# A change to a kernel

A Trainium2 kernel in raw Bass. Each change is traced through the code before it is run; then its result is given, and at the end why.

## The inputs

From the reference program:

~~~python
D_MODEL = 2048
BATCH = 1
SEQ = 256
DEPTH = 2
GRID_W = 64
D_MIX = D_MODEL
N_MIXERS = 4
D_GROUP = D_MIX // N_MIXERS
HEAD_DIM = 64
N_NA_HEADS = D_GROUP // HEAD_DIM
N_RET_HEADS = D_GROUP // HEAD_DIM
N_FFT_GROUPS = 4
FFT_GROUP_DIM = D_GROUP // N_FFT_GROUPS
NA_KH_MAX = 8
NA_KW = 16
RET_CHUNK = 128
CONV_WIDTH = 31
ROPE_BASE = 10000.0
EPS = 1e-6
N_IN_PIECES = 13
D_IN = N_IN_PIECES * D_GROUP
CTX_LEN = 256
N_MIXERS_2 = 2
N_POOL_LAYERS = (DEPTH + N_MIXERS_2 - 1) // N_MIXERS_2
N_MLA_LAYERS = DEPTH // N_MIXERS_2
POOL_WIDTH = D_MODEL
POOL_GROUPS = 4
POOL_GROUP_DIM = POOL_WIDTH // POOL_GROUPS
POOL_WINDOWS = (2, 4, 8, 16)
MLA_HEADS = 16
Q_LORA_RANK = 512
KV_LORA_RANK = 512
QK_NOPE_DIM = 128
QK_ROPE_DIM = 64
V_HEAD_DIM = 128
MLA_WIDTH = MLA_HEADS * V_HEAD_DIM
MLA_IN_WIDTH = Q_LORA_RANK + KV_LORA_RANK + QK_ROPE_DIM + MLA_WIDTH
MLA_SCALE = (QK_NOPE_DIM + QK_ROPE_DIM) ** -0.5
Q_BLOCK = 128
NORM_EPS = 1e-6
_drawn_inputs = setup_inputs
def setup_inputs(seed=0):
    out = dict(first_inputs(seed))
    for name, value in second_inputs(seed + 1).items():
        if name != "x":
            out[name + "_2"] = value
    return out
def setup_inputs(seed=0):
    import zlib
    import numpy as np
    out = dict(_drawn_inputs(seed))
    spreads = {}
    factors = {'norm_g': 8.0,
     'b_ada': 5.537,
     'na_rel_bias': 8.0,
     'conv_b': 8.0,
     'conv_ln_g': 8.0,
     'conv_ln_b': 8.0,
     'final_g': 29.602,
     'ada_b_2': 11.691,
     'pool_b_grp_2': 42.521,
     'mla_q_norm_2': 10.513,
     'post_norm_2': 3.232,
     'pool_scale_2': 4.172,
     'mla_kv_norm_2': 3.258}
    for name, (base, spread) in spreads.items():
        noise = np.random.default_rng([zlib.crc32(name.encode()), seed]).standard_normal(out[name].shape)
        drawn = base * np.exp(spread * noise) if base else spread * noise
        out[name] = __import__('jax').numpy.asarray(drawn.astype(out[name].dtype))
    for name, factor in factors.items():
        out[name] = (out[name] * factor).astype(out[name].dtype)
    return out
~~~

## The kernel

This version passes the check below. Parts that the changes do not touch are left out, as marked.

~~~python
from contextlib import ExitStack
import numpy as np
import concourse.bass as bass
from concourse import mybir
F32 = mybir.dt.float32
F32R = mybir.dt.float32r
ALU = mybir.AluOpType
ACT = mybir.ActivationFunctionType
AX_X = mybir.AxisListType.X
ds = bass.ds
P = 128
D = 2048
KT = D // P
SEQ = 256
TT = SEQ // P
DEPTH = 2
GRP = 512
NCH = GRP // P
# ... lines 19 to 28 left out
RING = 4
SLOT_K = 2
# ... lines 31 to 71 left out
ALL = SEQ + CTX
AT = ALL // P
# ... lines 74 to 76 left out
NOPE, ROPE, VD = 128, 64, 128
# ... lines 78 to 150 left out
def program(nc, x, w_in, w_small, w_out, ada_w, cols_d, rel_d, tab_d, ctx_in, pool_in, pool_grp, pool_out, mla_in,
# ... lines 152 to 154 left out
    with ExitStack() as ctx:
        def sb(name, shape, dt=F32, where=None):
            return (where or ctx).enter_context(nc.sbuf_tensor(name, shape, dt))
        def sem(name):
            return ctx.enter_context(nc.semaphore(name))
# ... lines 160 to 165 left out
        lgam = sb("lgam", [P, 32])
        mod = sb("mod", [P, 2, 48])
        csil = sb("csil", [P, 3, 16])
# ... lines 169 to 180 stand in the diff
        rq = sb("rq", [P, NCH * SEQ], where=phase_a)
        rk = sb("rk", [P, NCH * SEQ], where=phase_a)
        rv = sb("rv", [P, TT * GRP], where=phase_a)
        rsw = sb("rsw", [P, NCH * SEQ], where=phase_a)
        slab = sb("slab", [P, HEADS * 6 * GRID_W], where=phase_a)
        bm = sb("bm", [P, 6 * GRID_W], where=phase_a)
        sp_ = sb("sp_", [P, 2, TT * SEQ], where=phase_a)
        ptr = sb("ptr", [P, 2, TT * SEQ], where=phase_a)
        dec = sb("dec", [P, TT * SEQ], where=phase_a)
        gt = sb("gt", [P, NCH * SEQ], where=phase_a)
        yh = sb("yh", [P, NCH * SEQ], F32R, where=phase_a)
        yl = sb("yl", [P, NCH * SEQ], F32R, where=phase_a)
# ... lines 193 to 207 stand in the diff
        cqh = sb("cqh", [P, NCH, SEQ], F32R)
        cql = sb("cql", [P, NCH, SEQ], F32R)
        vb = sb("vb", [P, 2, AT * 2 * VD])
        krf = sb("krf", [P, ALL])
        rtab = sb("rtab", [P, 2 * SEQ + 2 * P])
# ... lines 213 to 217 left out
            return cols[:, a:a + n]
        def cu(name, i=0, n=1):
            return cur[:, CUR[name][0] + i:CUR[name][0] + i + n]
        csil_f = csil[:, :, :].rearrange("p c k -> p (c k)")
        ident = tb("ident")
        x2 = xs[:, :].rearrange("p (t n) -> p t n", t=TT)
        o = xs[:, :].rearrange("p (k t) -> p k t", k=KT)
        chunks = lambda a: a[:, :].rearrange("p (c t) -> p c t", c=NCH)
        tiles = lambda a: a[:, :].rearrange("p (c t) -> p c t", c=TT)
        fx, nv_, rv_ = tiles(rsw), tiles(nv), tiles(rv)
        uv = nq[:, :].rearrange("p (r n) -> p r n", r=2)
        rp = nk[:, :].rearrange("p (r n) -> p r n", r=2)
        u = slab[:, 0:NCH * PADDED].rearrange("p (c t) -> p c t", c=NCH)
        yc = slab[:, NCH * PADDED:NCH * PADDED + NCH * SEQ].rearrange("p (c t) -> p c t", c=NCH)
        slab_v = slab[:, :].rearrange("p (h e c) -> p h e c", h=HEADS, e=6)
# ... lines 233 to 238 stand in the diff
        def bc(a, n):
            return a.unsqueeze(1).broadcast_to([P, n, a.shape[1]])
        x4 = xb[:, :].rearrange("p (t n) -> p t n", t=AT)
        ob = xb[:, :].rearrange("p (k t) -> p k t", k=KT)
        om = xb[:, 0:KT * SEQ].rearrange("p (k t) -> p k t", k=KT)
        free_ = xb[:, KT * SEQ:2 * KT * SEQ]
# ... lines 245 to 247 left out
        ckvr = vb[:, :, :].rearrange("p a n -> p (a n)").rearrange("p (c t) -> p c t", c=NCH)
# ... lines 249 to 253 left out
        rope_c, rope_s, rope_w = rtab[:, 0:SEQ], rtab[:, SEQ:2 * SEQ], rtab[:, 2 * SEQ:2 * SEQ + P]
        idm = rtab[:, 2 * SEQ + P:2 * SEQ + 2 * P]
# ... lines 256 to 261 stand in the diff
            hl_ = [a[:, r, 0:SLOT_K * UQ_W].rearrange("p (k n) -> p k n", k=SLOT_K) for a in (wh, wl)]
            for a, z in ((0, NOPE), (NOPE, NOPE + ROPE)):
                yield (raw[:, :, :, a:z],
                       *(t[:, :, 2 * a:2 * z].rearrange("p k (h n) -> p k h n", h=2) for t in hl_))
        ps = ctx.enter_context(nc.psum_tensor("ps", [P, 8, 512], F32))
        def bank(i, n=1):
            return ps[:, i:i + n, :].rearrange("p b n -> p (b n)")
        w_landed = [sem(f"w_landed{r}") for r in range(RING)]
        w_hi, w_lo, w_used = sem("w_hi"), sem("w_lo"), sem("w_used")
        ada_landed = [sem(f"ada_landed{r}") for r in range(ADA_RING)]
        early_bufs = (nq, nk, nv, rq, rk, rv, rsw, gt)
        early_landed = [sem(f"early_landed{r}") for r in range(len(early_bufs))]
        ada_used = sem("ada_used")
        ada_cols = sem("ada_cols")
        ada_read = sem("ada_read")
        consts_in, x_in, slab_in = sem("consts_in"), sem("x_in"), sem("slab_in")
        set_up = sem("set_up")
        csil_ok = sem("csil_ok")
        dch = sem("dch")
        ach = sem("ach")
        ssq_ok, var_ok, std_ok, rstd_ok, xn_ok = (sem(n) for n in ("ssq_ok", "var_ok", "std_ok", "rstd_ok", "xn_ok"))
        xT_ps, ht_ok, h_hi, h_lo = sem("xT_ps"), sem("ht_ok"), sem("h_hi"), sem("h_lo")
        piece_out = sem("piece_out")
        piece_fin = sem("piece_fin")
        na_scores, na_biased, na_exp, na_probs = (sem("na_" + n) for n in ("scores", "biased", "exp", "probs"))
        na_turned, na_pt, na_pv, na_out = (sem("na_" + n) for n in ("turned", "pt", "pv", "out"))
        rt_lag, rt_dec, rt_scores, rt_p = (sem("rt_" + n) for n in ("lag", "dec", "scores", "p"))
        rt_pv, rt_out, rt_sq, rt_ssq, rt_var, rt_std, rt_done = (
            sem("rt_" + n) for n in ("pv", "out", "sq", "ssq", "var", "std", "done"))
        ft_uv, ft_uv_sb, ft_y, ft_hi, ft_lo = (sem("ft_" + n) for n in ("uv", "uv_sb", "y", "hi", "lo"))
        cv_y, cv_mean, cv_d, cv_sq, cv_var, cv_v, cv_std, cv_n, cv_s, cv_lo = (
            sem("cv_" + n) for n in ("y", "mean", "d", "sq", "var_ps", "v", "std", "n", "s", "lo"))
        cv_hi, cv_tap = sem("cv_hi"), sem("cv_tap")
        small_ok, small_mul = sem("small_ok"), sem("small_mul")
        o_hi, o_lo = sem("o_hi"), sem("o_lo")
        x_back = sem("x_back")
# ... lines 298 to 311 stand in the diff
            sem("a_" + n) for n in ("s", "max", "exp", "p", "T", "pt", "pv", "o", "q", "k", "sw", "rope"))
        y_copied = sem("y_copied")
        p_sc2, a_m1, a_r, a_r1 = sem("p_sc2"), sem("a_m1"), sem("a_r"), sem("a_r1")
# ... lines 315 to 337 left out
        def _(sp):
# ... lines 339 to 345 left out
            with sp.Fori(0, DEPTH) as l:
                for g, (kind, at, s) in enumerate(layer_slots()):
# ... lines 348 to 355 left out
                    dst = w_raw[:, g % RING, :].rearrange("p (o k n) -> p o k n", k=SLOT_K, o=1)
# ... lines 357 to 362 left out
            def load(g, src, width=512, k=SLOT_K):
                sp.wait_ge(w_lo, g + 1)
                dst = w_raw[:, g % RING, 0:k * width].rearrange("p (k n) -> p k n", k=k)
# ... lines 366 to 376 left out
            for kind, i, n, _ in MLA_STAGES:
                for s in range(n):
                    k = slice(SLOT_K * s, SLOT_K * s + SLOT_K)
                    if kind == "kr":
                        sp.wait_ge(w_lo, g + 1)
                        dst = w_raw[:, g % RING, :].rearrange("p (k h n) -> p k h n", k=8, h=2)
# ... lines 383 to 390 left out
            with sp.Fori(0, PAIRS) as p:
                for i in range(4):
# ... lines 393 to 396 left out
                    dst = w_raw[:, r, 0:SLOT_K * w].rearrange("p (k n) -> p k n", k=SLOT_K)
# ... lines 398 to 404 left out
        def _(pool):
# ... lines 406 to 424 left out
            pool.wait_ge(stored, 16)
            for l in range(DEPTH):
# ... lines 427 to 435 left out
                def x_out(q):
                    pool.wait_ge(res_ok, l * 4 + q + 1)
                    a = slice(q * GRP, (q + 1) * GRP)
                    pool.dma_start(save_t[:, :, a], x2[:, :, a]).then_inc(stored, 16)
                for i in range(6 * ADA_SLOTS):
                    if i == ADA_FIRST[OUT_STEP + 1] + ADA_RING:
                        pool.wait_ge(o_lo, l * 8 + 8)
                        pool.wait_ge(stored, 16 + 64 * l)
                        pool.dma_start(x2, save_t).then_inc(x_back, 16)
# ... lines 445 to 447 left out
                    lay, piece = (l, 4 + j) if j < 2 else (l + 1, j - 2)
                    n = 4 * ADA_SLOTS + l * 6 * ADA_SLOTS + i
# ... lines 450 to 469 stand in the diff
                a = slice(q * GRP, (q + 1) * GRP)
# ... lines 471 to 486 stand in the diff
                pe.matmul(dst, ah, bh, start=start, stop=False, skip_group_check=True)
                pe.matmul(dst, al, bh, start=False, stop=False, skip_group_check=True)
                return pe.matmul(dst, ah, bl, start=False, stop=stop, skip_group_check=True)
            def slot(g, count, turned, bank0, k0, first, last, act_h, act_l):
                r = g % RING
                pe.wait_ge(w_lo, count + RING + 1)
                for kk in range(SLOT_K):
                    a, z = first and kk == 0, last and kk == SLOT_K - 1
                    k = k0 + kk
# ... lines 496 to 507 left out
            def ada_columns(n, bank_=7):
                pe.wait_ge(ada_used, (n + 1) * ADA_SLOTS + ADA_RING)
                if not (isinstance(n, int) and n == 0):
                    pe.wait_ge(ada_read, n)
# ... lines 512 to 521 left out
            with pe.Fori(0, DEPTH) as l:
                pe.wait_ge(xn_ok, l + 1)
                for n in range(8):
                    if n == 0:
                        pe.wait_ge(ada_read, l * 6 + 4)
# ... lines 527 to 534 stand in the diff
                    h = t - NA0 - 2
                    if 0 <= h < HEADS:
# ... lines 537 to 667 left out
                for q in range(4):
                    pe.wait_ge(dg_ok, l * 4 + q + 1)
                    if q:
                        pe.wait_ge(row_ok, l * 4 + q)
                    pe.wait_ge(ada_read, l * 6 + ada_made[0])
# ... lines 673 to 677 left out
                    else:
                        pe.wait_ge(res_ok, l * 4 + q - 1)
                    for i in range(BLK):
                        g = (OUT_STEP + 2 * q) * RING + i
                        s = OUT_ORDER[i]
                        if i == RING and OUT_STEP + 2 * q + 1 in ADA_END:
                            mixers(OUT_STEP + 2 * q + 1)
# ... lines 685 to 691 stand in the diff
                pe.matmul(ps[:, 7, :], ones[:, :], diag, start=True, stop=True).then_inc(row_ps, 1)
            def turn_x(n):
                pe.wait_ge(b_xn, n + 1)
                for k in range(KT):
# ... lines 696 to 703 stand in the diff
                pe.wait_ge(w_lo, g + RING + 1)
                for kk in range(SLOT_K):
                    a, z = first and kk == 0, last and kk == SLOT_K - 1
                    for j in range(chunks_):
                        w = slice(kk * 512 + j * P, kk * 512 + (j + 1) * P)
                        b, c = bank0 + j // per, (j % per) * n
                        mm = mm3(ps[:, b, c:c + n], wh[:, r, w], wl[:, r, w], ah[:, k0 + kk, 0:n], al[:, k0 + kk, 0:n],
# ... lines 711 to 724 left out
            for kind, i, n, _ in POOL_STAGES:
                if kind == "u" and i == 0:
                    pe.wait_ge(b_ht, KT - 4)
# ... lines 728 to 751 left out
                else:
                    pe.wait_ge(p_y, i - 1)
                    if i == 2:
                        ada_columns(20, 0)
                        pe.wait_ge(ada_read, 21)
                for s in range(n):
# ... lines 758 to 767 left out
                    else:
                        if i == 0:
                            pe.wait_ge(p_olo, s + 1)
                        slot_N(g, 4 * (i % 2), k0, s == 0, s == n - 1, bh, bl, AT)
# ... lines 772 to 774 left out
            for q in range(4):
                pe.wait_ge(t_dg, q + 1)
                pe.wait_ge(p_y, 4)
                if q:
                    pe.wait_ge(t_row, q)
# ... lines 780 to 786 stand in the diff
                    pe.wait_ge(b_ht, KT + KT - 4)
                elif kind == "cq":
                    pe.wait_ge(b_ht, KT + KT)
                elif kind == "kr":
                    ada_columns(22)
                    pe.wait_ge(ada_read, 23)
# ... lines 793 to 931 left out
            for q in range(4):
                pe.wait_ge(t_dg, 4 + q + 1)
                pe.wait_ge(a_o, MLA_HEADS)
                if q:
                    pe.wait_ge(t_row, 4 + q)
                pe.matmul(ps[:, 0, :], ones[:, :], dgm, start=True, stop=True).then_inc(t_ps, 1)
        @block.scalar
        def _(act):
            made = [0]
            def link(ins):
                made[0] += 1
                ins.then_inc(ach, 1)
                act.wait_ge(ach, made[0])
# ... lines 945 to 947 left out
            for i, n in enumerate(("c", "c2", "cctx")):
                link(act.activation(csil[:, i, :], cl(n, 0, 16), ACT.Silu))
            link(act.activation(small[:, 0:32], cl("logit", 0, 32), ACT.Abs))
            act.activation(small[:, 0:32], small[:, 0:32], ACT.Exp, scale=-1.0).then_inc(csil_ok, 1)
            def his(t, base, turn):
                for i in range(RING):
                    g = t * RING + i
                    act.wait_ge(w_landed[g % RING], turn * 16 + (t + 1) * 16)
                    act.wait_ge(w_used, base + g + 1)
                    act.activation(wh[:, g % RING, :], w_raw[:, g % RING, :], ACT.Copy).then_inc(w_hi, 1)
# ... lines 958 to 975 stand in the diff
                                   ACT.Copy).then_inc(h_hi, 1)
                def pieces_out(t):
                    p = t // 2 - 1
                    name = NAMES[p]
                    src = bank(2 * (p % 2), 2)
                    if name in ("na_q", "na_k", "na_v", "ret_v", "fft_x"):
                        dst = {"na_q": nq, "na_k": nk, "na_v": nv, "ret_v": rv, "fft_x": rsw}[name][:, :]
# ... lines 983 to 985 left out
                        act.activation(dst, src, ACT.Copy, scale=sc).then_inc(piece_out, 1)
                    elif name in ("ret_q", "ret_k"):
                        dst = rq if name == "ret_q" else rk
# ... lines 989 to 992 left out
                        for b in range(4):
                            c = b ^ 1
                            ins = act.activation(rsw[32 * b:32 * b + 32, :], src[32 * c:32 * c + 32, :], ACT.Copy,
                                                 scale=sc)
                        ins.then_inc(piece_out, 1)
                    elif name == "cv_a":
                        act.activation(u[:, :, HALO:HALO + SEQ], src.rearrange("p (c t) -> p c t", c=NCH),
                                       ACT.Copy).then_inc(piece_out, 1)
# ... lines 1001 to 1012 left out
                def mixers(t):
# ... lines 1014 to 1019 stand in the diff
                        act.wait_ge(na_turned, l * HEADS + h + 1)
                        if h >= 2:
                            act.wait_ge(na_pv, l * HEADS + h - 1)
                        act.activation(ptr[:, h % 2, :], ps[:, 5, :], ACT.Copy).then_inc(na_pt, 1)
                    h = t - NA0
                    if 0 <= h < HEADS:
                        act.wait_ge(na_biased, l * HEADS + h + 1)
                        for i in range(TT):
                            s = sp_[:, h % 2, i * SEQ:(i + 1) * SEQ]
                            ins = act.activation(s, s, ACT.Exp, bias=small[:, 46 + i:47 + i],
                                                 accum_out=small[:, 48 + i:49 + i])
# ... lines 1031 to 1036 left out
                    if 0 <= h < HEADS and h % 2:
                        act.wait_ge(rt_out, l * 4 + h // 2 + 1)
                        act.activation(sq_t, o[:, 8 + h // 2, :], ACT.Square).then_inc(rt_sq, 1)
# ... lines 1040 to 1049 left out
                    if t == LN0:
                        act.wait_ge(cv_d, l + 1)
                        act.activation(gt[:, :], yc.rearrange("p c t -> p (c t)"), ACT.Square).then_inc(cv_sq, 1)
                    if t == LN0 + 1:
                        rsqrt_std(cv_v, l + 1, ln_t, cv_std)
                        act.wait_ge(cv_n, l + 1)
                        for c in range(NCH):
                            g_, b_ = cu("ln_g", c), cu("ln_b", c)
                            act.activation(yc[:, c, :], yc[:, c, :], ACT.Silu, bias=b_, scale=g_).then_inc(cv_s, 1)
                        act.wait_ge(cv_s, l * NCH + 4)
                        act.activation(sh[:, :], yc.rearrange("p c t -> p (c t)"), ACT.Copy).then_inc(cv_hi, 1)
                for t in range(STEPS):
# ... lines 1062 to 1065 left out
                    if t in (SMALL_STEP, SMALL_STEP + 1):
                        for i in range(4):
# ... lines 1068 to 1073 left out
                            act.activation(hh[:, k:k + 2, :], o[:, k:k + 2, :], ACT.Copy).then_inc(o_hi, 1)
                    if t >= OUT_STEP and (t - OUT_STEP) % 2 == 0:
                        q = (t - OUT_STEP) // 2
                        act.wait_ge(row_ps, l * 4 + q + 1)
# ... lines 1078 to 1114 stand in the diff
                                   ACT.Copy).then_inc(b_hi, 1)
            def y_out(n, src, dst, t0, q, tiles_):
                act.activation(dst, src, ACT.Copy).then_inc(y_copied, 1)
                act.wait_ge(y_copied, n + 1)
                for t in range(tiles_):
                    ins = act.activation(src[:, t, :], src[:, t, :], ACT.Square,
# ... lines 1121 to 1128 stand in the diff
                    if i:
                        act.wait_ge(p_ps, 4 * i)
                    act.activation(ub[:, :, :], bank4(0, 4), ACT.Copy).then_inc(p_u, 1)
                elif kind == "grp":
# ... lines 1133 to 1138 stand in the diff
                        if s == 6:
                            act.wait_ge(p_grp, 16)
                        elif s == 0:
                            act.wait_ge(p_grp, 12)
                        act.activation(bh[:, 2 * s:2 * s + 2, :], ob[:, 2 * s:2 * s + 2, :], ACT.Copy).then_inc(p_ohi, 1)
                elif kind == "out":
                    q = i - 1
                    act.wait_ge(p_olo, 8)
                    y_out(q, bank4(4 * (q % 2), 4), x4[:, :, q * GRP:(q + 1) * GRP], 24, q, AT)
# ... lines 1148 to 1156 left out
            def tail(n, q, width, row_, off):
                act.wait_ge(t_ps, n + q + 1)
                if q:
                    act.wait_ge(t_mul, off + q * width)
                act.activation(row_, bank(4, 2) if width == 4 else ps[:, 0, :], ACT.Copy).then_inc(t_row, 1)
# ... lines 1162 to 1168 stand in the diff
                    act.activation(ckvr, bank4(0, 4), ACT.Copy).then_inc(m_out, 1)
                    act.wait_ge(m_out, 1)
                    act.activation(sqb, ckvr, ACT.Square).then_inc(m_sq, 1)
                elif kind == "kr":
                    act.wait_ge(w_used, KR0 + RING)
                    act.activation(cqr, bank(4, 2).rearrange("p (c t) -> p c t", c=NCH), ACT.Copy).then_inc(m_out, 1)
                    rsqrt_std(m_var, 1, rs_t, m_std)
                    act.wait_ge(m_out, 2)
                    act.activation(sqb[:, :, 0:SEQ], cqr, ACT.Square).then_inc(m_sq, 1)
                    act.wait_ge(m_n, 1)
                    act.activation(kvh[:, :, :], ckvr, ACT.Copy).then_inc(m_hi, 1)
                elif kind == "g" and i == 0:
                    act.activation(krr, ps[:, 6, :], ACT.Copy).then_inc(m_out, 1)
                    rsqrt_std(m_var, 2, rs_t[:, 0:SEQ], m_std)
                    act.wait_ge(m_n, 2)
# ... lines 1184 to 1189 stand in the diff
                for s in range(n):
                    hi(g, n16=1 + landed_twice(g))
# ... lines 1192 to 1196 left out
            def his_pair(p, which):
                for i in which:
# ... lines 1199 to 1202 left out
                    if i >= 2:
                        act.activation(wh[:, r, :], w_raw[:, r, :], ACT.Copy).then_inc(w_hi, 1)
# ... lines 1205 to 1208 left out
            def q_out(p, b):
                act.wait_ge(w_used, p * 4 + (PAIR0 + 2 + RING))
                act.activation(qm[:, b, :], bank(0, 2)[:, 0:768], ACT.Copy).then_inc(a_q, 1)
            def kv_out(p, b):
                act.wait_ge(w_used, p * 4 + (PAIR0 + 4 + RING))
                act.activation(km[:, b, :], bank(4, 2), ACT.Copy)
                act.activation(vb[:, b, :], bank(6, 2), ACT.Copy).then_inc(a_k, 1)
# ... lines 1216 to 1275 left out
        def _(dve):
            made = [0]
            def link(ins):
                made[0] += 1
                ins.then_inc(dch, 1)
                dve.wait_ge(dch, made[0])
            def ada_slot(buf, landed, land, k, vecs, c0):
                dve.wait_ge(landed, land)
                for v in range(vecs):
# ... lines 1285 to 1287 left out
                    else:
                        ins = dve.scalar_tensor_tensor(ada_acc[:, v, :], buf, c, ada_acc[:, v, :],
                                                       ALU.mult, ALU.add)
                ins.then_inc(ada_used, 1)
            def ada_result(n, kind, half, bias, norm, bank_=7):
# ... lines 1293 to 1295 left out
                ins = dve.tensor_tensor(m, src, bc(bias, 2), ALU.add)
# ... lines 1297 to 1327 left out
            def residual(l, q):
                dve.wait_ge(w_used, l * SLOTS_A + (OUT_STEP + 2 * q + 2) * RING + RING)
                dve.wait_ge(row_ok, l * 4 + q + 1)
                if q == 0:
                    dve.wait_ge(x_back, l * 16 + 16)
                y = bank(2 * (q % 2), 2).rearrange("p (t n) -> p t n", t=TT)
                g_ = gt[:, :].rearrange("p (t n) -> p t n", t=TT)
                if q:
                    dve.wait_ge(res_ok, l * 4 + q)
                dve.tensor_tensor(g_, y, bc(row, TT), ALU.mult).then_inc(gated, 1)
                dve.wait_ge(gated, l * 4 + q + 1)
                m = x2[:, :, q * GRP:(q + 1) * GRP]
                dve.tensor_tensor(m, m, g_, ALU.add).then_inc(res_ok, 1)
            def lo(t, i, base):
                g = t * RING + i
                dve.wait_ge(w_hi, base + g + 1)
# ... lines 1344 to 1350 stand in the diff
            def diag_row(n, src):
                for j in range(4):
                    ins = dve.tensor_scalar(diag[:, j * P:(j + 1) * P], ident, src[:, j:j + 1], None, ALU.mult)
                ins.then_inc(dg_ok, 1)
# ... lines 1355 to 1360 stand in the diff
                    else:
                        v_ = lgam[:, ds(l * per, n)] if name == "lgam" else csil_f[:, ds(l * per, n)]
# ... lines 1363 to 1365 left out
                for n in range(9):
                    if n < 8:
# ... lines 1368 to 1370 left out
                        for kk in range(2):
# ... lines 1372 to 1381 left out
                def rotate(a, n):
                    a = chunks(a)
                    w_ = chunks(rsw)
                    dve.tensor_tensor(a, a, bc(tb("rot_cos"), NCH), ALU.mult).then_inc(rot, 1)
# ... lines 1386 to 1412 left out
                def convolve(first, last):
                    for i in range(first, last):
# ... lines 1415 to 1422 left out
                        else:
                            dve.wait_ge(cv_tap, l * (TAPS * NCH) + i - NCH + 1)
                            ins = dve.scalar_tensor_tensor(yc[:, c, :], u[:, c, tap:tap + SEQ], w_, yc[:, c, :],
# ... lines 1426 to 1522 left out
                for t in range(STEPS):
# ... lines 1524 to 1535 left out
                    if CONV0 <= t < LN0:
                        n = -(-TAPS * NCH // CONV_STEPS)
                        convolve((t - CONV0) * n, min((t - CONV0 + 1) * n, TAPS * NCH))
                        if t == LN0 - 1:
                            dve.wait_ge(cv_tap, l * (TAPS * NCH) + TAPS * NCH)
                            dve.tensor_copy(small[:, 52:53], small[:, 44:45]).then_inc(cv_y, 1)
                    if t == OUT_STEP:
                        for m in range(2):
                            dst = o[:, 12 * m:12 * m + 4, :]
# ... lines 1545 to 1558 left out
                            diag_row(None, mod[:, 0, 32 + 4 * q:36 + 4 * q])
                    if t > OUT_STEP and (t - OUT_STEP) % 2 == 0:
# ... lines 1561 to 1586 stand in the diff
                    if k < KT:
                        if k >= 2:
                            dve.wait_ge(b_lo, n * KT + k - 1)
                        dve.wait_ge(b_T, n * KT + k + 1)
                        for v in range(2):
                            a = slice(v * SEQ, (v + 1) * SEQ)
                            ins = dve.tensor_scalar(buf(k)[:, a], ps[:, k % 8, a], mod[:, v, 16 + k:17 + k],
                                                    mod[:, v, k:k + 1], ALU.mult, ALU.add)
                        ins.then_inc(b_ht, 1)
                    if k:
                        dve.wait_ge(b_hi, n * KT + k)
                        dve.tensor_tensor(bl[:, k - 1, :], buf(k - 1), bh[:, k - 1, :].bitcast(F32),
                                          ALU.subtract).then_inc(b_lo, 1)
            def ada_more(n, vecs):
                if n % ADA_SLOTS:
# ... lines 1602 to 1608 stand in the diff
                    k = 4 * i + c
                    dve.tensor_scalar(ob[:, k, :], ob[:, k, :], cl("p_scale", k), None, ALU.mult).then_inc(p_sc2, 1)
                    dve.wait_ge(p_sc2, k + 1)
                    dve.scalar_tensor_tensor(ob[:, k, :], ps[:, 4 + c, :], cl("b_grp", k), ob[:, k, :], ALU.add,
# ... lines 1613 to 1654 left out
            def y_norm(n, tiles_, t0):
# ... lines 1656 to 1663 left out
                dve.wait_ge(t_gp, n + 1)
            def tail(n, q, v_count, dg, ident_, row_, y, add, width, off):
                if q:
                    dve.wait_ge(t_ps, 4 * n + q)
                for v in range(v_count):
                    for j in range(4):
                        ins = dve.tensor_scalar(dg[:, v * 512 + j * P:v * 512 + (j + 1) * P], ident_,
                                                mod[:, v, 32 + 4 * q + j:33 + 4 * q + j], None, ALU.mult)
                ins.then_inc(t_dg, 1)
                if q == 0:
                    dve.wait_ge(b_std, 2 if n == 0 else 4)
                    link(dve.reciprocal(st[:, 16:16 + width], st[:, 12:12 + width]))
                dve.wait_ge(t_row, 4 * n + q + 1)
                c = slice(q * GRP, (q + 1) * GRP)
                for t in range(width):
                    r_ = row_[:, (t // TT) * 512:(t // TT) * 512 + 512]
                    dve.scalar_tensor_tensor(y[:, t, c], y[:, t, c], st[:, 16 + t:17 + t], r_, ALU.mult,
                                             ALU.mult).then_inc(t_mul, 1)
                if n == 0:
                    dve.wait_ge(t_x, 32 * (q + 1))
                elif q == 0:
                    dve.wait_ge(x_back, 16 * DEPTH + 16)
                for t in range(width):
                    dve.wait_ge(t_mul, off + q * width + t + 1)
                    dst, x_ = add(t, c)
# ... lines 1689 to 1696 stand in the diff
                    ada_result(22, 2, 0, cl("b_ada", 3 * 48 + 32, 8), None)
                    dve.wait_ge(m_ssq, 1)
                    dve.tensor_scalar(rs_t, ps[:, 7, :], 1.0 / LORA, EPS, ALU.mult, ALU.add).then_inc(m_var, 1)
                    dve.wait_ge(m_std, 1)
                    link(dve.reciprocal(rs_t, rs_t))
                    for c in range(NCH):
                        ins = dve.scalar_tensor_tensor(ckvr[:, c, :], ckvr[:, c, :], cl("kv_norm", c), rs_t, ALU.mult,
# ... lines 1704 to 1707 left out
                elif kind == "g" and i == 0:
                    dve.wait_ge(m_ssq, 2)
                    dve.tensor_scalar(rs_t[:, 0:SEQ], ps[:, 7, 0:SEQ], 1.0 / LORA, EPS, ALU.mult,
                                      ALU.add).then_inc(m_var, 1)
                    dve.wait_ge(m_std, 2)
                    link(dve.reciprocal(rs_t[:, 0:SEQ], rs_t[:, 0:SEQ]))
                    for c in range(NCH):
                        ins = dve.scalar_tensor_tensor(cqr[:, c, :], cqr[:, c, :], cl("q_norm", c), rs_t[:, 0:SEQ],
# ... lines 1716 to 1728 left out
            def los_pair(p, which):
                for i in which:
# ... lines 1731 to 1736 left out
                    else:
                        for raw, hi_, lo_ in uq_parts(r):
                            ins = dve.tensor_tensor(lo_, raw, hi_.bitcast(F32), ALU.subtract)
# ... lines 1740 to 1848 left out
    args.append(nc.dram_tensor("x_save", (SEQ, D), F32, kind="Internal").ap())
# ... lines 1850 to 1853 left out
~~~

## The check

Each version is built for the chip and then run in the instruction-level simulator with its race detector on. The run must end, and the outputs must be finite and agree with the reference within bounds. A version can fail by a data race, a semaphore race, a deadlock, NaN or inf, wrong values, a read of memory that it has not written, or a refusal by the build. The simulator fills memory that was never written with NaN and refuses most reads of bytes that still belong to an earlier tile.

## Change 1, to the kernel above

~~~diff
--- before.py
+++ after.py
@@ -169,12 +169,12 @@
         ones = sb("ones", [P, P])
         small = sb("small", [P, 64])
         phase_a = ExitStack()
+        xs = sb("xs", [P, KT * SEQ], where=phase_a)
         scr = sb("scr", [P, 3, 32], where=phase_a)
         cur = sb("cur", [P, CURW], where=phase_a)
         hh = sb("hh", [P, KT, SEQ], F32R, where=phase_a)
         hl = sb("hl", [P, KT, SEQ], F32R, where=phase_a)
         tab = sb("tab", [P, TABW], where=phase_a)
-        xs = sb("xs", [P, KT * SEQ], where=phase_a)
         nq = sb("nq", [P, NCH * SEQ], where=phase_a)
         nk = sb("nk", [P, NCH * SEQ], where=phase_a)
         nv = sb("nv", [P, TT * GRP], where=phase_a)
@@ -193,15 +193,14 @@
         sh = sb("sh", [P, NCH * SEQ], F32R, where=phase_a)
         sl = sb("sl", [P, NCH * SEQ], F32R, where=phase_a)
         phase_a.close()
+        xb = sb("xb", [P, AT * D])
         bh = sb("bh", [P, KT, ALL], F32R)
         bl = sb("bl", [P, KT, ALL], F32R)
-        xb = sb("xb", [P, AT * D])
         phase_p = ExitStack()
         ub = sb("ub", [P, AT, 512], where=phase_p)
         ph = sb("ph", [P, NCH, ALL], F32R, where=phase_p)
         pl = sb("pl", [P, NCH, ALL], F32R, where=phase_p)
         ptab = sb("ptab", [P, 4 * TT * SEQ], where=phase_p)
-        pid = sb("pid", [P, P], where=phase_p)
         phase_p.close()
         kvh = sb("kvh", [P, NCH, ALL], F32R)
         kvl = sb("kvl", [P, NCH, ALL], F32R)
@@ -233,6 +232,7 @@
         norm_t = sp_[:, 0, 0:SEQ]
         sq_t = sp_[:, 1, 0:SEQ]
         ln_t = sp_[:, 0, SEQ:2 * SEQ]
+        turn_d = sp_[:, 1, SEQ:2 * SEQ]
         ht = ptr
         diag = ptr[:, 0, :]
         row = dec[:, :]
@@ -256,6 +256,7 @@
         rq_t = ada_f[:, 2560:2816]
         dg2, rows2 = ptab[:, 0:1024], ptab[:, 1024:2048]
         dgm, rowm = ada_f[:, 1536:2048], ada_f[:, 2048:2560]
+        turn_b = lambda n: vb[:, 1, 0:512] if n else ub[:, 2, :]
         st = small
         def uq_parts(r):
             raw = w_raw[:, r, 0:SLOT_K * UQ_W].rearrange("p (k h n) -> p k h n", k=SLOT_K, h=2)
@@ -298,14 +299,15 @@
         dg_ok, row_ps, row_ok = sem("dg_ok"), sem("row_ps"), sem("row_ok")
         mod_ok, rot, halo, na_sum, gated, dch_l = (sem(n) for n in ("mod_ok", "rot", "halo", "na_sum", "gated", "dch_l"))
         cur_ok = sem("cur_ok")
-        res_ok, x_saved = sem("res_ok"), sem("x_saved")
-        fin_n, fin_x, stored = sem("fin_n"), sem("fin_x"), sem("stored")
+        res_ok, ssum_ok = sem("res_ok"), sem("ssum_ok")
+        fin_x, stored = sem("fin_x"), sem("stored")
         b_in, b_ssq, b_var, b_std, b_rstd, b_xn, b_T, b_ht, b_hi, b_lo = (
             sem("b_" + n) for n in ("in", "ssq", "var", "std", "rstd", "xn", "T", "ht", "hi", "lo"))
         p_u, p_ps, p_hi, p_lo, p_gate, p_grp, p_ohi, p_olo, p_y, p_sc = (
             sem("p_" + n) for n in ("u", "ps", "hi", "lo", "gate", "grp", "ohi", "olo", "y", "sc"))
-        t_gp, t_dg, t_ps, t_row, t_x, t_mul, t_add, t_save = (
-            sem("t_" + n) for n in ("gp", "dg", "ps", "row", "x", "mul", "add", "save"))
+        t_gp, t_dg, t_ps, t_row, t_x, t_mul, t_add = (
+            sem("t_" + n) for n in ("gp", "dg", "ps", "row", "x", "mul", "add"))
+        tabs_in = sem("tabs_in")
         m_out, m_sq, m_ssq, m_var, m_std, m_n, m_hi, m_lo, m_kr = (
             sem("m_" + n) for n in ("out", "sq", "ssq", "var", "std", "n", "hi", "lo", "kr"))
         a_s, a_max, a_exp, a_p, a_T, a_pt, a_pv, a_o, a_q, a_k, a_sw, a_rope = (
@@ -450,20 +452,19 @@
                     ada_load(n, lay, piece, i % ADA_SLOTS, n)
                 for q in range(len(X_OUT_AT), 4):
                     x_out(q)
+            save_v, ctx_v = (a.rearrange("(t p) n -> p t n", p=P) for a in (x_save, ctx_in))
+            pool.wait_ge(res_ok, 4 * DEPTH)
+            pool.dma_start(x4[:, TT:AT, :], ctx_v).then_inc(b_in, 16)
+            pool.dma_start(rtab[:, :], rope_tab_d).then_inc(tabs_in, 16)
+            pool.dma_start(ptab[:, :], pool_tab_d).then_inc(tabs_in, 16)
             pool.wait_ge(fin_x, 4)
             pool.wait_ge(stored, 16 + 64 * DEPTH)
-            save_v, ctx_v = (a.rearrange("(t p) n -> p t n", p=P) for a in (x_save, ctx_in))
             pool.dma_start(save_v, x2).then_inc(stored, 16)
-            pool.wait_ge(stored, 32 + 64 * DEPTH)
-            pool.wait_ge(row_ok, 4 * DEPTH + 4)
-            pool.dma_start(x4[:, 0:TT, :], save_v).then_inc(b_in, 16)
-            pool.dma_start(x4[:, TT:AT, :], ctx_v).then_inc(b_in, 16)
-            pool.dma_start(ptab[:, :], pool_tab_d).then_inc(b_in, 16)
-            pool.dma_start(pid[:, :], rope_tab_d[:, 2 * SEQ + P:2 * SEQ + 2 * P]).then_inc(b_in, 16)
             for i in range(6 * ADA_SLOTS):
                 j = i // ADA_SLOTS
                 ada_load(ADA_POOL0 + i, *((2, 4 + j) if j < 2 else (3, j - 2)), i % ADA_SLOTS, ADA_POOL0 + i)
             pool.wait_ge(p_sc, 1)
+            pool.wait_ge(stored, 32 + 64 * DEPTH)
             for q in range(4):
                 if q:
                     pool.wait_ge(t_add, 4 * q)
@@ -471,16 +472,16 @@
                 pool.dma_start(ub[:, 0:TT, :], save_v[:, :, a]).then_inc(t_x, 16)
                 pool.dma_start(ub[:, TT:AT, :], ctx_v[:, :, a]).then_inc(t_x, 16)
             pool.wait_ge(t_add, 16)
-            pool.dma_start(save_v, x4[:, 0:TT, :]).then_inc(t_save, 16)
-            pool.dma_start(rtab[:, :], rope_tab_d).then_inc(t_save, 16)
+            pool.dma_start(save_v, x4[:, 0:TT, :]).then_inc(stored, 16)
             for i in range(2 * ADA_SLOTS):
                 n = ADA_MLA0 + i
                 ada_load(n, 3, 4 + i // ADA_SLOTS, i % ADA_SLOTS, n)
             pool.wait_ge(p_olo, 16)
+            pool.wait_ge(stored, 48 + 64 * DEPTH)
             pool.dma_start(x4[:, 0:TT, :], save_v).then_inc(x_back, 16)
             pool.wait_ge(t_add, 16 + 8)
             pool.dma_start(out.rearrange("(t p) n -> p t n", p=P), x4[:, 0:TT, :]).then_inc(stored, 16)
-            pool.wait_ge(stored, 48 + 64 * DEPTH)
+            pool.wait_ge(stored, 64 + 64 * DEPTH)
         @block.tensor
         def _(pe):
             def mm3(dst, ah, al, bh, bl, start, stop):
@@ -527,8 +528,9 @@
                     for kk in range(2):
                         for t in range(TT):
                             k = 2 * n + kk
-                            mm = pe.transpose(ps[:, n, kk * SEQ + t * P:kk * SEQ + (t + 1) * P],
-                                              x2[:, t, k * P:(k + 1) * P], ident)
+                            mm = pe.matmul(ps[:, n, kk * SEQ + t * P:kk * SEQ + (t + 1) * P],
+                                           x2[:, t, k * P:(k + 1) * P], turn_d[:, t * P:(t + 1) * P],
+                                           start=True, stop=True)
                     mm.then_inc(xT_ps, 1)
                 ada_made = [4]
                 def mixers(t):
@@ -685,7 +687,6 @@
                         if q == 0:
                             pe.wait_ge(o_lo, l * 8 + i + 1)
                         slot(g, l * SLOTS_A + g, False, 2 * (q % 2), SLOT_K * s, i == 0, i == BLK - 1, hh, hl)
-            pe.wait_ge(fin_n, 1)
             for q in range(4):
                 pe.wait_ge(dg_ok, 4 * DEPTH + q + 1)
                 pe.wait_ge(row_ok, 4 * DEPTH + q)
@@ -696,8 +697,8 @@
                     if k >= 8:
                         pe.wait_ge(b_ht, n * KT + k - 7)
                     for t in range(AT):
-                        mm = pe.transpose(ps[:, k % 8, t * P:(t + 1) * P], x4[:, t, k * P:(k + 1) * P],
-                                          idm if n else pid[:, :])
+                        mm = pe.matmul(ps[:, k % 8, t * P:(t + 1) * P], x4[:, t, k * P:(k + 1) * P],
+                                       turn_b(n)[:, t * P:(t + 1) * P], start=True, stop=True)
                     mm.then_inc(b_T, 1)
             def slot_T(g, bank0, k0, first, last, ah, al, n, chunks_=NCH, per=1):
                 r = g % RING
@@ -780,7 +781,6 @@
                 for v in range(2):
                     mm = pe.matmul(ps[:, 4 + v, :], ones[:, :], dg2[:, v * 512:(v + 1) * 512], start=True, stop=True)
                 mm.then_inc(t_ps, 1)
-            pe.wait_ge(t_save, 32)
             turn_x(1)
             for kind, i, n, _ in MLA_STAGES:
                 if kind == "ckv":
@@ -958,18 +958,24 @@
             def rsqrt_std(sem_in, n, dst, sem_out):
                 act.wait_ge(sem_in, n)
                 act.activation(dst, dst, ACT.Sqrt).then_inc(sem_out, 1)
+            def squares(n, q):
+                act.wait_ge(ssq_ok, n)
+                for t in range(TT):
+                    ins = act.activation(sp_[:, t, :], x2[:, t, q * GRP:(q + 1) * GRP], ACT.Square,
+                                         accum_out=small[:, 53 + 4 * t + q:54 + 4 * t + q])
+                ins.then_inc(ssq_ok, 1)
             act.wait_ge(x_in, 16)
+            for q in range(4):
+                if q == 0:
+                    for t in range(TT):
+                        ins = act.activation(sp_[:, t, :], x2[:, t, 0:GRP], ACT.Square,
+                                             accum_out=small[:, 53 + 4 * t:54 + 4 * t])
+                    ins.then_inc(ssq_ok, 1)
+                else:
+                    squares(q, q)
             with act.Fori(0, DEPTH) as l:
                 base = l * SLOTS_A
-                act.wait_ge(ada_read, l * 6 + 4)
-                for t in range(TT):
-                    act.activation(bank(4 * t, 4), x2[:, t, :], ACT.Square,
-                                   accum_out=small[:, 40 + t:41 + t]).then_inc(ssq_ok, 1)
                 rsqrt_std(var_ok, l + 1, small[:, 42:44], std_ok)
-                act.wait_ge(rstd_ok, l + 1)
-                act.wait_ge(stored, l * 64 + 16)
-                act.activation(x2[:, 0, :], x2[:, 0, :], ACT.Copy, scale=small[:, 44:45])
-                act.activation(x2[:, 1, :], x2[:, 1, :], ACT.Copy, scale=small[:, 45:46]).then_inc(xn_ok, 1)
                 for n in range(8):
                     act.wait_ge(ht_ok, l * 8 + n + 1)
                     act.activation(hh[:, 2 * n:2 * n + 2, :].rearrange("p k t -> p (k t)"), ht[:, n % 2, :],
@@ -1014,6 +1020,8 @@
                     h = t - NA0 - 2
                     if 0 <= h < HEADS and h % 2:
                         act.wait_ge(na_pv, l * HEADS + h + 1)
+                        if h == 1:
+                            act.wait_ge(stored, l * 64 + 16)
                         act.activation(o[:, 4 + h // 2, :], ps[:, 6, 0:SEQ], ACT.Copy).then_inc(na_out, 1)
                     h = t - NA0 - 1
                     if 0 <= h < HEADS:
@@ -1078,37 +1086,38 @@
                         if q:
                             act.wait_ge(res_ok, l * 4 + q)
                         act.activation(row, ps[:, 7, :], ACT.Copy).then_inc(row_ok, 1)
+                        if q:
+                            squares(l * 4 + (4 + q - 1), q - 1)
                 act.wait_ge(res_ok, l * 4 + 4)
-            for t in range(TT):
-                act.activation(bank(4 * t, 4), x2[:, t, :], ACT.Square,
-                               accum_out=small[:, 40 + t:41 + t]).then_inc(ssq_ok, 1)
+                squares(l * 4 + 7, 3)
+            def squares_b(n, q, dst):
+                if n == 0 and q == 0:
+                    act.wait_ge(ssq_ok, 4 * DEPTH + 4)
+                else:
+                    act.wait_ge(b_ssq, n * 4 + q)
+                for t in range(AT):
+                    ins = act.activation(dst[:, t, :], x4[:, t, q * GRP:(q + 1) * GRP], ACT.Square,
+                                         accum_out=small[:, 24 + 4 * t + q:25 + 4 * t + q])
+                ins.then_inc(b_ssq, 1)
             rsqrt_std(var_ok, DEPTH + 1, small[:, 42:44], std_ok)
-            act.wait_ge(rstd_ok, DEPTH + 1)
-            act.wait_ge(stored, 64 * DEPTH + 16)
-            act.activation(x2[:, 0, :], x2[:, 0, :], ACT.Copy, scale=small[:, 44:45])
-            act.activation(x2[:, 1, :], x2[:, 1, :], ACT.Copy, scale=small[:, 45:46]).then_inc(fin_n, 1)
             for q in range(4):
                 act.wait_ge(row_ps, 4 * DEPTH + q + 1)
                 if q:
                     act.wait_ge(fin_x, q)
                 act.activation(row, ps[:, 7, :], ACT.Copy).then_inc(row_ok, 1)
+                if q == 1:
+                    act.wait_ge(b_in, 16)
+                if q:
+                    squares_b(0, q - 1, ub)
+            act.wait_ge(fin_x, 4)
+            squares_b(0, 3, ub)
             def hi(g, n16=1):
                 r = g % RING
                 act.wait_ge(w_landed[r], 16 * (g // RING + n16))
                 act.wait_ge(w_used, g + 1)
                 act.activation(wh[:, r, :], w_raw[:, r, :], ACT.Copy).then_inc(w_hi, 1)
             def norm_tokens(n):
-                for t in range(AT):
-                    act.activation(bank(4 * (t % 2), 4), x4[:, t, :], ACT.Square,
-                                   accum_out=st[:, 8 + t:9 + t]).then_inc(b_ssq, 1)
-                    act.wait_ge(b_ssq, n * AT + t + 1)
                 rsqrt_std(b_var, n + 1, st[:, 12:16], b_std)
-                act.wait_ge(b_rstd, n + 1)
-                if n:
-                    act.wait_ge(t_save, 32)
-                for t in range(AT):
-                    ins = act.activation(x4[:, t, :], x4[:, t, :], ACT.Copy, scale=st[:, 16 + t:17 + t])
-                ins.then_inc(b_xn, 1)
                 for k in range(KT):
                     act.wait_ge(b_ht, n * KT + k + 1)
                     act.activation(bh[:, k, :], (ub[:, k % 2, :] if n == 0 else vb[:, 0, (k % 2) * 512:(k % 2 + 1) * 512]),
@@ -1121,8 +1130,6 @@
                                          accum_out=st[:, t0 + 4 * t + q:t0 + 4 * t + q + 1])
                 ins.then_inc(p_y, 1)
             bank4 = lambda i, n: bank(i, n).rearrange("p (t n) -> p t n", t=n)
-            act.wait_ge(b_in, 64)
-            act.wait_ge(row_ok, 4 * DEPTH + 4)
             norm_tokens(0)
             def pool_extras(kind, i):
                 if kind == "gate":
@@ -1133,6 +1140,8 @@
                     for c in range(NCH):
                         act.wait_ge(p_ps, 4 * i + c + 1)
                         act.activation(ph[:, c, :], ps[:, c, :], ACT.Copy).then_inc(p_hi, 1)
+                    if i == 0:
+                        act.wait_ge(stored, 32 + 64 * DEPTH)
                     act.activation(ob[:, 4 * i:4 * i + 4, :], bank4(4, 4), ACT.Silu).then_inc(p_gate, 1)
                 elif kind == "out" and i == 0:
                     for s in range(8):
@@ -1162,7 +1171,11 @@
             rsqrt_std(p_sc, 1, st[:, 12:16], b_std)
             for q in range(4):
                 tail(0, q, 4, rows2, 0)
+                if q:
+                    act.wait_ge(t_add, 4 * q)
+                    squares_b(1, q - 1, pl)
             act.wait_ge(t_add, 16)
+            squares_b(1, 3, pl)
             norm_tokens(1)
             def mla_extras(kind, i):
                 if kind == "cq":
@@ -1184,6 +1197,8 @@
                     act.activation(cqh[:, :, :], cqr, ACT.Copy).then_inc(m_hi, 1)
                 else:
                     j = i - 1
+                    if j == 0:
+                        act.wait_ge(stored, 48 + 64 * DEPTH)
                     act.activation(om[:, 4 * j:4 * j + 4, :], bank((0, 2, 4, 0)[j], 2).rearrange("p (c t) -> p c t", c=4),
                                    ACT.Silu).then_inc(m_out, 1)
             for kind, i, n, _ in MLA_STAGES:
@@ -1344,7 +1359,10 @@
                 dve.tensor_tensor(wl[:, g % RING, :], w_raw[:, g % RING, :], wh[:, g % RING, :].bitcast(F32),
                                   ALU.subtract).then_inc(w_lo, 1)
             def rstd_of_x(n):
-                dve.wait_ge(ssq_ok, 2 * n + 2)
+                dve.wait_ge(ssq_ok, 4 * n + 4)
+                dve.tensor_reduce(small[:, 40:42], small[:, 53:61].rearrange("p (t q) -> p t q", q=4), AX_X,
+                                  ALU.add).then_inc(ssum_ok, 1)
+                dve.wait_ge(ssum_ok, n + 1)
                 dve.tensor_scalar(small[:, 42:44], small[:, 40:42], 1.0 / D, EPS, ALU.mult, ALU.add).then_inc(var_ok, 1)
                 dve.wait_ge(std_ok, n + 1)
                 dve.reciprocal(small[:, 44:46], small[:, 42:44]).then_inc(rstd_ok, 1)
@@ -1355,6 +1373,11 @@
             with dve.Fori(0, DEPTH) as l:
                 base = l * SLOTS_A
                 rstd_of_x(l)
+                dve.wait_ge(rstd_ok, l + 1)
+                for t in range(TT):
+                    ins = dve.tensor_scalar(turn_d[:, t * P:(t + 1) * P], ident, small[:, 44 + t:45 + t], None,
+                                            ALU.mult)
+                ins.then_inc(xn_ok, 1)
                 for name, (a, src, per, shift, n) in CUR.items():
                     if src:
                         v_ = cols[:, ds(l * per + (COLS[src] + shift), n)]
@@ -1561,26 +1584,33 @@
                         residual(l, (t - OUT_STEP) // 2 - 1)
                 residual(l, 3)
                 assert linked[0] == LINKS, linked
-            rstd_of_x(DEPTH)
             for q in range(4):
                 if q:
                     dve.wait_ge(row_ps, 4 * DEPTH + q)
                 diag_row(None, cl("final_g", 4 * q, 4))
                 if q == 0:
-                    dve.wait_ge(fin_n, 1)
+                    rstd_of_x(DEPTH)
+                    dve.wait_ge(rstd_ok, DEPTH + 1)
                 dve.wait_ge(row_ok, 4 * DEPTH + q + 1)
-                m = x2[:, :, q * GRP:(q + 1) * GRP]
-                dve.tensor_tensor(m, m, bc(row, TT), ALU.mult).then_inc(fin_x, 1)
+                for t in range(TT):
+                    m = x2[:, t, q * GRP:(q + 1) * GRP]
+                    ins = dve.scalar_tensor_tensor(m, m, small[:, 44 + t:45 + t], row, ALU.mult, ALU.mult)
+                ins.then_inc(fin_x, 1)
             def lo_of(g, width=SLOT_K * 512):
                 r = g % RING
                 dve.wait_ge(w_hi, g + 1)
                 dve.tensor_tensor(wl[:, r, 0:width], w_raw[:, r, 0:width], wh[:, r, 0:width].bitcast(F32),
                                   ALU.subtract).then_inc(w_lo, 1)
             def h_of(n):
-                dve.wait_ge(b_ssq, n * AT + AT)
+                dve.wait_ge(b_ssq, n * 4 + 4)
+                link(dve.tensor_reduce(st[:, 8:12], st[:, 24:40].rearrange("p (t q) -> p t q", q=4), AX_X, ALU.add))
                 dve.tensor_scalar(st[:, 12:16], st[:, 8:12], 1.0 / D, EPS, ALU.mult, ALU.add).then_inc(b_var, 1)
                 dve.wait_ge(b_std, 1 if n == 0 else 3)
                 dve.reciprocal(st[:, 16:20], st[:, 12:16]).then_inc(b_rstd, 1)
+                dve.wait_ge(b_rstd, n + 1)
+                for t in range(AT):
+                    ins = dve.tensor_scalar(turn_b(n)[:, t * P:(t + 1) * P], idm, st[:, 16 + t:17 + t], None, ALU.mult)
+                ins.then_inc(b_xn, 1)
                 dve.wait_ge(mod_ok, 6 if n == 0 else 8)
                 buf = lambda k: ub[:, k % 2, :] if n == 0 else vb[:, 0, (k % 2) * 512:(k % 2 + 1) * 512]
                 for k in range(KT + 1):
@@ -1602,7 +1632,7 @@
                     dve.wait_ge(ada_used, n + ADA_RING)
                 r, turn = (n - ADA_EARLY) % ADA_RING, (n - ADA_EARLY) // ADA_RING
                 ada_slot(ada_raw[:, r, :], ada_landed[r], 16 * (turn + 1), n % ADA_SLOTS, vecs, csil[:, 1, :])
-            dve.wait_ge(b_in, 64)
+            dve.wait_ge(tabs_in, 32)
             h_of(0)
             def grp_out(i):
                 for c in range(NCH):
@@ -1689,8 +1719,7 @@
                     dve.tensor_tensor(dst, y[:, t, c], x_, ALU.add).then_inc(t_add, 1)
             y_norm(0, AT, 24)
             for q in range(4):
-                tail(0, q, 2, dg2, pid[:, :], rows2, x4, lambda t, c: (x4[:, t, c], ub[:, t, :]), AT, 0)
-            dve.wait_ge(t_save, 32)
+                tail(0, q, 2, dg2, idm, rows2, x4, lambda t, c: (x4[:, t, c], ub[:, t, :]), AT, 0)
             h_of(1)
             def mla_extras(kind, i):
                 if kind == "kr":
~~~

### Trace

1. Hunks in order.
- Allocation: `xs` becomes first in `phase_a`, `xb` first after its close; `pid` goes.
- Views: `turn_d` = `sp_[:, 1, SEQ:2 * SEQ]`; `turn_b(n)` = `ub[:, 2, :]` or `vb[:, 1, 0:512]`.
- Semaphores: `ssum_ok`, `tabs_in` added; `x_saved`, `fin_n`, `t_save` removed.
- Pool queue: ctx, `rtab`, `ptab` loaded after `res_ok` 8; the reload of x4's first half goes; `stored` counts change.
- PE: transposes become matmuls against a scaled diagonal; waits on `fin_n` and `t_save` go.
- ACT: squares per quarter into `small` 53..60 and 24..39; in-place scalings of `x2` and `x4` go with their `stored` and `t_save` waits; new `stored` waits before the first `o`, `ob`, `om` writes.
- DVE: reductions of the partial sums, diagonals, and a final `x2` scaling that folds in rstd.

2. Do x2 and x4 coincide? `xs` is 16*256*4 = 16384 bytes. `xb` is 4*2048*4 = 32768 and starts where `xs` started. `x4[:, 0:TT, :]` is 2*2048*4 = 16384 bytes with the same (t n) order, so the final x2 is already x4's first half. Dropping the reload loses no value.

3. Is the matmul the same transpose? The Trainium skill's TensorE page gives `lhsT.T @ rhs`. With lhsT = x2[tok, d] and rhs = diag(rstd), out[d, tok] = x[tok, d]*rstd[tok]. That equals the old scale and turn. Operands are SBUF fp32, output is 128 columns in one bank, with start and stop both true, so nothing accumulates across neighbours.

4. `ssq_ok` counts. Before the loop: the q = 0 block gives 1, then squares(1..3) give 4. Layer 0: q=1 waits 4*0+4 = 4, q=2 waits 5, q=3 waits 6, and squares(7, 3) reaches 8. Layer 1 ends at 12. `rstd_of_x(n)` waits 4n+4: 4, 8, 12. `squares_b(0, 0)` waits 12. `b_ssq` runs 0 to 4, then 4 to 8; `h_of` waits 4 and 8. These agree.

5. Can squares' scratch `sp_` destroy `turn_d`? The diagonal is written after `ssq_ok` 4l+4, when that layer's squares are complete. The next squares follow `res_ok` l*4+1, hence a whole output block that depends on the transposes. `xn_ok` releases PE after DVE wrote it. The order holds.

6. Bank waits. The removed ACT `ada_read` wait protected `bank(4 * t, 4)`, which ACT no longer writes. PE keeps `pe.wait_ge(ada_read, l * 6 + 4)` before its own bank writes.

7. `x2` in layers 0 and 1. `o` overlays `x2`, and the store must end first. ACT has `act.wait_ge(stored, l * 64 + 16)` at h = 1 before its `na_out` write: 16 at l=0, 80 at l=1, the full totals outstanding. The DVE lines that write the other parts of `o` are left out; retention's `sq_t` shares `sp_` with the NA scores, which suggests it follows NA. No verdict is drawn there.

8. The other end: the final norm. The removed ACT lines were `act.wait_ge(stored, 64 * DEPTH + 16)` followed by the in-place scaling of `x2`. That wait held back the first overwrite until every `x_out` had finished reading `x2`. Now the first overwrite is DVE's `dve.scalar_tensor_tensor(m, m, small[:, 44 + t:45 + t], row, ALU.mult, ALU.mult)`. Which line orders it after the stores?
The stores: for l = 1, `pool.wait_ge(res_ok, l * 4 + q + 1)` then `pool.dma_start(save_t[:, :, a], x2[:, :, a]).then_inc(stored, 16)`, unconditional for all four quarters; pool's later wait for 16+64*2 = 144 counts them. So x_out(3) starts after `res_ok` 8 and reads x2[:, :, 1536:2048].
The DVE side waits on: `row_ps`, `ssq_ok` 12, `ssum_ok`, `std_ok`, `rstd_ok`, `row_ok` 9..12. ACT's `row_ok` waits on `row_ps` and `fin_x`; at q = 1, after issuing `row_ok` 10, ACT waits on `b_in` 16. PE waits `dg_ok` and `row_ok`. None is `stored`.

9. Does `b_in` close it? Pool issues the ctx load after the x_outs, and ACT waits `b_in` after issuing `row_ok` 10, so it can precede only fin quarters 2 and 3. It is another DMA's semaphore. The DMA page tells an author to rely on the first DMA's own completion semaphore. It does describe strongly ordered increments per SDMA engine, which could physically cover quarter 3 if all engines took part. Quarters 0 and 1 of the final scaling precede that wait altogether; the only cover would be later `ada_landed` waits in left-out lines, again other DMAs' increments. `pool.wait_ge(stored, 16 + 64 * DEPTH)` stands after `fin_x` 4, too late to guard the DVE write. So the DVE write and the x_out reads of the same SBUF bytes have no direct ordering.

10. The x_save contents matter only as DRAM scratch here: it is rewritten by `pool.dma_start(save_v, x2)` after 144. Values would likely survive; the access still has no direct ordering.

11. Later `stored` counts: 144, save_v 160, second save 176, out 192. Waits 32+128 = 160, 48+128 = 176 and 64+128 = 192 match. ACT holds the first `ob` write for 160 and the first `om` write for 176, closing those in-place reuses.

12. Early loads. Ctx lands on `scr`, `cur` and part of `hh`; `res_ok` 8 follows `w_used` for all output slots, so `hh` is finished. From the `xb` base, `ptab` spans 122880..131072; `dec` starts at 100224 plus the left-out CURW and TABW bytes, so overlap cannot be decided exactly. `idm` replaces `pid`, and `dve.wait_ge(tabs_in, 32)` precedes its first read. `turn_b(1)` at 126976 overlays `rows2`, whose last reader is DVE's own tail.

13. Weighing: arithmetic, counts and shapes agree and no wait cycle appears. The fault met first is the lost store-completion wait before the final in-place scaling of `x2`, a write-after-read against DMA. A data race is forecast; the residual doubt is whether the detector credits queue order among the pool's DMAs.

Verdict before the run: it fails with a data race (chance of passing: 27 in 100).

### Result

The version read memory that it had not written, or went out of bounds.

~~~text
RuntimeError: Attempt to read data for sbuf tensor xb (id: 40) accessed memory that's potentially conflicting with
  - xs (line 157, 
~~~

## Trying a fix

The message, cut after `xs (line 157,`, refuses a read through `xb` (id 40) of bytes last written through `xs`. The reload removed from the pool queue had written `x4[:, 0:TT, :]` through `xb`. Now the last writer is `dve.scalar_tensor_tensor(m, m, ...)` with `m` in `x2`. The first such read is `squares_b(0, 0, ub)`, whose t = 0 and 1 lie in those 16384 bytes; equal addresses do not transfer ownership. A repair must write the final values through `x4`. Doing so in the scaling itself keeps the reload away and serves the squares and the turns. The save must then read `x4` as well. The same DVE write also lacks the store wait that step 8 missed, so `stored` 144 is restored there.

~~~diff
--- before.py
+++ after.py
@@ -460,5 +460,5 @@
             pool.wait_ge(fin_x, 4)
             pool.wait_ge(stored, 16 + 64 * DEPTH)
-            pool.dma_start(save_v, x2).then_inc(stored, 16)
+            pool.dma_start(save_v, x4[:, 0:TT, :]).then_inc(stored, 16)
             for i in range(6 * ADA_SLOTS):
                 j = i // ADA_SLOTS
@@ -1592,8 +1592,10 @@
                     rstd_of_x(DEPTH)
                     dve.wait_ge(rstd_ok, DEPTH + 1)
+                    dve.wait_ge(stored, 16 + 64 * DEPTH)
                 dve.wait_ge(row_ok, 4 * DEPTH + q + 1)
                 for t in range(TT):
-                    m = x2[:, t, q * GRP:(q + 1) * GRP]
-                    ins = dve.scalar_tensor_tensor(m, m, small[:, 44 + t:45 + t], row, ALU.mult, ALU.mult)
+                    c = slice(q * GRP, (q + 1) * GRP)
+                    ins = dve.scalar_tensor_tensor(x4[:, t, c], x2[:, t, c], small[:, 44 + t:45 + t], row, ALU.mult,
+                                                   ALU.mult)
                 ins.then_inc(fin_x, 1)
             def lo_of(g, width=SLOT_K * 512):
~~~

Each quarter is read through `xs` and written through `xb` at the same addresses, so later `x4` reads find bytes that `xb` owns and no quarter of `xs` is read afterwards. The added wait counts every `x_out`; the next `stored` increment follows `fin_x` 4, so it races with nothing. The risk lies in ownership coarser than bytes, and in the early writes to `ub` and `ptab`, whose overlap with `diag` and `row` depends on left-out widths. A pass is somewhat likelier than not. Chance of passing: 66 in 100.

The patched version passed the check.

The pass confirms the ownership cause. Moving the write to `x4` leaves the values and addresses as before, so that part only quiets the check (not run on a chip). "A repair must write the final values through `x4`" is too strong: the save, the squares and the turns could instead read the final values through `x2`, whose bytes `xs` still owns (not run). The `stored` wait holds the first scaling until all the stores end. The `ub` and `ptab` worry guessed at left-out widths.

## Why change 1 failed

The deciding rule comes from the check: it refuses most reads of bytes that still belong to an earlier tensor, and sharing an address does not transfer ownership. Before the change, the pool queue's `pool.dma_start(x4[:, 0:TT, :], save_v).then_inc(b_in, 16)` protected the reads through `x4`, by rewriting the bytes through the later tensor. On a chip the refused read would likely find the right values (not run).

The trace in hindsight. Step 2 reached the exact place and stopped at "Dropping the reload loses no value." That holds for the bytes, and the address and layout arithmetic is right, but equal addresses were taken as enough for the check. Who had written the bytes under the name `xb` before the first `x4` read was never asked. The separate `sb("xs", ...)` and `sb("xb", ...)`, the deleted reload and the stated refusal showed the failure before the run.

Steps 8 and 9 found that no printed `stored` wait stands between the layer-1 `x_out` reads and the final in-place scaling. That is a true reading of the printed lines, but step 13 made it the forecast, and the run reported the ownership fault instead. The patched version puts the wait back, so its pass does not show whether the race detector would have objected without it. The DMA page's advice to wait on the first DMA's own semaphore stands. The recounts in steps 4, 11 and 12 hold.

To carry over. When a change deletes a reload because two separately allocated tensors share an address, check that each first read has a write through its own tensor; this simulator tracks ownership as well as bytes.
